# A change to a kernel

A Trainium2 kernel in raw Bass. Each change is traced through the code before it is run; then its result is given, and at the end why.

## The inputs

From the reference program:

~~~python
D_MODEL = 1024
BATCH = 1
SEQ = 256
DEPTH = 4
GRID_W = 64
CTX_LEN = 256
N_MIXERS = 3
N_A = (DEPTH + 2) // 3
N_B = (DEPTH + 1) // 3
N_C = DEPTH // 3
D_FF = 2816
FFN_CONV = 3
A_HEADS = 16
A_KV_HEADS = 4
A_HEAD_DIM = 64
A_WINDOW = 128
A_BLOCK = 128
ROPE_BASE = 10000.0
B_HEADS = 8
B_HEAD_DIM = 128
B_CONV = 3
B_CHUNK = 64
C_HEADS = 4
C_KEY_DIM = 128
C_VAL_DIM = 256
C_GATE_RANK = 16
C_GATE_TAU = 16.0
C_CHUNK = 64
NORM_EPS = 1e-5
DN_ALPHA = (2 * DEPTH) ** 0.25
DN_BETA = (8 * DEPTH) ** -0.25
kernel_name = 'hybrid_interleaved_swa_gdn_gla_prefix_dit'
~~~

The reference program's inputs, by name, type and shape:

~~~text
x: float32 [1, 256, 1024]
c: float32 [1, 1024]
ctx: float32 [1, 256, 1024]
c_ctx: float32 [1024]
ada_w: float32 [4, 1024, 6144]
ada_b: float32 [4, 6144]
ln_g: float32 [4, 2, 1024]
ln_b: float32 [4, 2, 1024]
ffn_w_up: float32 [4, 1024, 5632]
ffn_conv_w: float32 [4, 3, 2816]
ffn_conv_b: float32 [4, 2816]
ffn_w_down: float32 [4, 2816, 1024]
attn_w_qkv: float32 [2, 1024, 1536]
attn_sink: float32 [2, 16]
attn_w_o: float32 [2, 1024, 1024]
gdn_w_in: float32 [1, 1024, 4128]
gdn_conv_w: float32 [1, 3, 3072]
gdn_a_log: float32 [1, 2, 8]
gdn_dt_bias: float32 [1, 2, 8]
gdn_norm_w: float32 [1, 128]
gdn_w_o: float32 [1, 1024, 1024]
gla_w_in: float32 [1, 1024, 3104]
gla_w_gate2: float32 [1, 2, 16, 512]
gla_gate_b: float32 [1, 2, 512]
gla_norm_w: float32 [1, 256]
gla_w_o: float32 [1, 1024, 1024]
~~~

## The kernel

This version passes the check below. Parts that the changes do not touch are left out, as marked.

~~~python
from contextlib import ExitStack, contextmanager
import numpy as np
import concourse.bass as bass
from concourse import mybir
ALU = mybir.AluOpType
ACT = mybir.ActivationFunctionType
AX = mybir.AxisListType
F32 = mybir.dt.float32
F32R = mybir.dt.float32r
U8 = mybir.dt.uint8
P = 128
D = 1024
KT = D // P
CTX = 256
SEQ = 256
TOK = CTX + SEQ
TT = TOK // P
DEPTH = 4
LAYERS = 4
D_FF = 2816
FT = D_FF // P
EPS = 1e-5
ALPHA = (2 * DEPTH) ** 0.25
# ... lines 24 to 31 stand in the diff
A_Q = A_HEADS * A_HD
A_SCALE = A_HD ** -0.5
# ... lines 34 to 44 left out
CONVW = lambda l, tap: 3 * P + (l * 3 + tap) * FT
CONVB = lambda l: 3 * P + DEPTH * 3 * FT + l * FT
CVEC = 3 * P + DEPTH * 4 * FT
# ... lines 48 to 50 left out
ROWT = 7
ROWS = (96, 96, 128, 128, 128, 112, 75)
STAT = ((4, 5), (0, 1))
K_ID, K_ONE, K_MEAN, K_TRI, K_TRIB, K_STR, K_STRB, K_ROT, K_AM = [P * i for i in range(9)]
# ... lines 55 to 61 stand in the diff
    c[:, K_ID:K_ID + P] = np.eye(P)
    c[:, K_ONE:K_ONE + P] = 1
    c[:, K_MEAN:K_MEAN + P] = 1.0 / D
# ... lines 65 to 81 left out
    c[:, K_COS:K_COS + SEQ] = np.cos(ang).T[i % half]
    c[:, K_SIN:K_SIN + SEQ] = np.sin(ang).T[i % half]
# ... lines 84 to 89 stand in the diff
        m[:, n], m[:, NL + n] = up, up.T
    m[:, 2 * NL] = np.eye(P)
    return c, m.reshape(P, -1)
class Engine:
    def __init__(self, eng, own, gate):
        self.eng, self.own, self.gate = eng, own, gate
        self.at, self.turn = {}, None
    def skip(self, sem, n=1):
        k = sem.name
        self.at[k] = self.at.get(k, 0) + n
    def next(self, sem, n=1):
        self.skip(sem, n)
        v = self.at[sem.name]
        return v if self.turn is None else v + self.turn[0] * self.turn[1][sem.name]
    def step(self):
        self.skip(self.own)
        return 1
    def count(self):
        return self.next(self.own, 0)
    def stand(self):
        if self.turn is not None:
            self.eng.sem_inc(self.gate, 1)
    @contextmanager
    def loop(self, n, per):
        per = {s.name: k for s, k in per.items()}
        before = dict(self.at)
# ... lines 116 to 123 left out
def build(nc, a, out):
    with ExitStack() as ctx:
        top = [nc.sbuf_base + (-nc.sbuf_base) % 64]
        def sb(name, shape, dt=F32, at=None):
            size = int(np.prod(shape[1:])) * (1 if dt == U8 else 4)
            if at is None:
                at = top[0]
                top[0] += (size + 63) // 64 * 64
            assert at + size <= nc.sbuf_usable_end, (name, at + size)
            return nc.alloc_sbuf_tensor_at(name, shape, dt, offset=at)
        sem = lambda n: ctx.enter_context(nc.semaphore(n))
        bank = [ctx.enter_context(nc.psum_tensor(f"bank{i}", [P, 512], F32)) for i in range(8)]
        con = sb("con", [P, K_N])
        msk = sb("msk", [P, 2 * NL + 1, P], U8)
        vec = sb("vec", [P, ROWT * P])
# ... lines 139 to 145 stand in the diff
        w_lo = sb("w_lo", [P, 4, PIECE], F32R)
        U0 = top[0]
# ... lines 148 to 150 left out
        ada_w = sb("ada_w", [P, 2, UNIT])
        ada_0 = sb("ada_0", [P, ADA_SLOTS, UNIT], at=U0)
# ... lines 153 to 159 stand in the diff
        warm = sb("warm", [P, 1])
        gdp = sb("gdp", [P, 2, 2 * B_HEADS])
# ... lines 162 to 165 left out
        xin = sb("xin", [P, TT, D], at=AR0)
        rows = sb("rows", [P, ROWT, P], at=AR0 + TT * D * 4)
        msk_f = sb("msk_f", [P, 2 * NL + 1, P], at=AR0 + (TT * D + ROWT * P) * 4)
        xout = sb("xout", [P, 2, D], at=AR0)
        g = sb("g", [P, FT, TOK], at=AR0)
        gs_hi = sb("gs_hi", [P, 4, TOK], F32R, at=AR0 + FT * K4)
        gs_lo = sb("gs_lo", [P, 4, TOK], F32R, at=AR0 + (FT + 4) * K4)
        cv = sb("cv", [P, 2, TOK], at=AR0 + (FT + 8) * K4)
# ... lines 174 to 195 left out
        bt = [[sb(f"b{n}{d}", [P, 4, P], at=U0 + (7 * d + i) * K4) for i, n in enumerate(("D", "E", "AT", "NL", "T", "TT", "A"))]
              for d in range(2)]
# ... lines 198 to 208 left out
        cS = sb("cS", [P, C_HEADS, C_VD], at=LN0)
        cF = sb("cF", [P, 2, TOK], at=LN0 + 2 * K4)
        cb = sb("cb", [P, 2, TOK], at=LN0 + 4 * K4)
        clow = sb("clow", [33, TOK], at=LN0)
        cw2 = sb("cw2", [33, 2 * C_K], at=LN0 + K4)
        clg = sb("clg", [P, 3, TOK], at=LN0 + 3 * K4)
        ctw = sb("ctw", [P, KT, C_TAIL], at=LN0 + 6 * K4)
        clt = sb("clt", [P, P], at=LN0 + 6 * K4 + 1024)
        cel = sb("cel", [P, C_HEADS, TT], at=LN0 + 6 * K4 + 1536)
# ... lines 218 to 220 left out
        w_split = sem("piece_split")
# ... lines 222 to 229 stand in the diff
        st_ready = sem("silu_c_ready")
# ... lines 231 to 241 left out
        u_ready = sem("u_ready")
# ... lines 243 to 314 left out
        own = {e: sem(f"{e}_step") for e in ("sp", "act", "pe", "dve", "pool")}
        gates = {e: sem(f"{e}_turn") for e in ("sp", "act", "pe", "dve", "pool")}
# ... lines 317 to 334 left out
        toks = lambda l: slice(CTX if last(l) else 0, TOK)
        seqs = lambda l: (1,) if last(l) else (0, 1)
        half = lambda s: slice(s * CTX, s * CTX + 256)
        ident = con[:, K_ID:K_ID + P]
# ... lines 339 to 345 stand in the diff
            sp = Engine(eng, own["sp"], gates["sp"])
            unit = [0]
            def load(src, ks=KT):
                s = unit[0] % 2
                if unit[0] >= 2:
                    eng.wait_ge(w_split, sp.next(w_split, 4))
                    sp.stand()
                dst = w_raw[:, s, :].rearrange("p (k n) -> p k n", k=ks)
                eng.dma_start(dst, src).then_inc(w_loaded[s], 16)
# ... lines 355 to 362 stand in the diff
            for n, w in enumerate((a["gdn_a_log"], a["gdn_dt_bias"])):
# ... lines 364 to 373 left out
            for t, r0, src in small:
                eng.dma_start(rows[r0:r0 + src.shape[0], t, :], src).then_inc(s_con, 16)
            eng.dma_start(xin[:, 0:2, :], a["ctx"][0].rearrange("(t p) d -> p t d", p=P)).then_inc(s_in, 16)
            eng.dma_start(xin[:, 2:4, :], a["x"][0].rearrange("(t p) d -> p t d", p=P)).then_inc(s_in, 16)
# ... lines 378 to 384 stand in the diff
                    sp.skip(u_ready, 2 * KT)
                if KIND[l] == "attn":
                    for n in range(6):
                        load(column(a["attn_w_qkv"][slot], n * 256))
                    wo = a["attn_w_o"][slot]
                if l == 0:
                    eng.wait_ge(ada_done, sp.next(ada_done, ADA_SLOTS))
                    load_ada(ADA_FIRST)
                    load_ada(ADA_FIRST + 1)
                    for n in range(2):
                        load(column(wo, n * 256))
                    for n in range(ADA_FIRST + 2, ADA_UNITS):
                        load_ada(n)
                if KIND[l] == "gdn":
# ... lines 399 to 401 left out
                    eng.wait_ge(u_ready, sp.next(u_ready, KT))
# ... lines 403 to 407 left out
                if KIND[l] == "gla":
# ... lines 409 to 411 left out
                    eng.wait_ge(w2_zero, sp.next(w2_zero))
# ... lines 413 to 432 left out
            for t in range(2):
                eng.wait_ge(x_out, sp.next(x_out))
# ... lines 435 to 437 left out
        def _(eng):
            pool = Engine(eng, own["pool"], gates["pool"])
            unit = [0]
            def split(n=1):
                for _ in range(n):
# ... lines 443 to 445 left out
                    for q in range(4):
# ... lines 447 to 449 left out
                        src = w_raw[:, s, q * PIECE:(q + 1) * PIECE]
                        eng.tensor_scalar(w_hi[:, q, :], src, 1.0, 0.0, ALU.mult, ALU.add).then_inc(pool.own, pool.step())
                        eng.wait_ge(pool.own, pool.count())
                        pool.stand()
                        eng.tensor_tensor(w_lo[:, q, :], src, w_hi[:, q, :].bitcast(F32), ALU.subtract).then_inc(w_split, 1)
                    unit[0] += 1
            def new_x(l, w):
                for t in range(KT):
                    eng.wait_ge(uhi_ready, pool.next(uhi_ready))
                    T = toks(l)
                    eng.tensor_scalar(x[:, t, T], x[:, t, T], vec[:, LNG(l, w, t):LNG(l, w, t) + 1],
                                      vec[:, LNB(l, w, t):LNB(l, w, t) + 1], ALU.mult, ALU.add).then_inc(x_ready, 1)
# ... lines 462 to 482 left out
            def linear_attention():
                for d in range(2):
                    for n in range(C_HEADS * (NL + 2)):
                        h, v = divmod(n, NL + 2)
                        eng.wait_ge(f_ready, pool.next(f_ready))
                        if (d, n) == (0, 0):
                            eng.memset(cqf[:], 0.0).then_inc(pool.own, pool.step())
                            eng.memset(ckf[:], 0.0).then_inc(pool.own, pool.step())
                            eng.wait_ge(pool.own, pool.count())
# ... lines 492 to 529 left out
        def _(eng):
            act = Engine(eng, own["act"], gates["act"])
            def make_u(l_aff, w, l):
                S = toks(l)
# ... lines 534 to 546 left out
            def attention(l):
                slot, T = l // 3, toks(l)
                qts = range(T.start // P, TT)
                for n in range(5):
                    eng.wait_ge(w_done, act.next(w_done, 4))
                    for m in range(2):
                        b = bank[(n % 2) * 2 + m]
                        dst, S = (aq[:, 2 * n + m, T], T) if n < 4 else (ak[:, m, :], slice(0, TOK))
# ... lines 555 to 595 left out
            def delta_net():
                tail_hi()
                for n in range(13):
                    if n < 12:
# ... lines 600 to 606 left out
                        for m in range(2):
                            j = 2 * n + m
                            eng.wait_ge(conv_done, act.next(conv_done))
                            dst = (bq, bk, bo)[j // 8][:, j % 8, :]
# ... lines 611 to 615 left out
                    if 1 <= n <= 8:
                        for m in range(2):
                            eng.wait_ge(ss_ready, act.next(ss_ready))
                            eng.activation(brn[:, m, :], bank[4 + m][:], ACT.Sqrt, bias=con[:, K_COL + 1:K_COL + 2]).then_inc(rt_ready, 1)
                    if n < 8:
                        eng.wait_ge(act.own, act.count())
# ... lines 622 to 631 left out
                eng.wait_ge(act.own, act.count())
# ... lines 633 to 665 left out
            def linear_attention():
# ... lines 667 to 680 left out
                for i in range(8):
# ... lines 682 to 686 left out
                    eng.wait_ge(act.own, act.count())
                    eng.activation(r, r, ACT.Exp, scale=-1.0).then_inc(act.own, act.step())
                    eng.wait_ge(act.own, act.count())
                    eng.activation(r, r, ACT.Ln, bias=1.0).then_inc(l1_ready, 1)
                eng.wait_ge(la_ready, act.next(la_ready, 3))
                for d in range(2):
                    for n in range(C_HEADS * (NL + 2)):
                        h, v = divmod(n, NL + 2)
                        B, F = cb[:, h % 2, :], cF[:, n % 2, :]
                        if v == 0:
                            eng.wait_ge(cum_ready, act.next(cum_ready))
                            if (d, h) > (0, 1):
                                eng.wait_ge(act.own, act.count())
# ... lines 700 to 714 left out
            def head_finish(o, gate, heads, dim):
                for i in range(len(heads) + 2):
                    if 0 <= i - 1 < len(heads):
# ... lines 718 to 721 left out
                        eng.activation(sq[:, j % 2, :], bank[4 + j % 2][:], ACT.Sqrt, bias=con[:, K_COL + 2:K_COL + 3],
# ... lines 723 to 726 left out
                    if i - 2 >= 0:
                        for t in heads[i - 2]:
                            eng.wait_ge(og2_ready, act.next(og2_ready))
# ... lines 730 to 737 stand in the diff
                    eng.wait_ge(c_ready, act.next(c_ready))
# ... lines 739 to 741 left out
                act.skip(sq_used, 3)
                eng.wait_ge(act.own, act.count())
                eng.activation(warm[:], con[:, K_COL:K_COL + 1], ACT.Sqrt).then_inc(act.own, act.step())
# ... lines 745 to 751 stand in the diff
            for l in range(LAYERS):
                T = toks(l)
# ... lines 754 to 758 left out
                if KIND[l] == "gla":
                    act.skip(st_upd, 16)
                    linear_attention()
                    head_finish(co, cg, [(2 * h, 2 * h + 1) for h in range(C_HEADS)], C_VD)
# ... lines 763 to 781 stand in the diff
                    eng.wait_ge(w_done, act.next(w_done, 4))
                    act.stand()
                    for m in range(2):
                        f = i * 2 + m
                        eng.activation(cv[:, m, T], bank[m][:, T], ACT.Identity,
# ... lines 787 to 812 stand in the diff
                        act.stand()
                    eng.activation(gs_hi[:, slot, T], gf, ACT.Copy).then_inc(gs_h, 1)
                eng.wait_ge(g_done, act.next(g_done, 2))
                act.skip(g_done, -2)
                for f in range(4):
                    g_hi(f, g[:, f, T], False)
                with act.loop(4, {w_done: 8}) as i:
                    for j in range(4):
                        g_hi(j, g[:, bass.ds(i * 4 + 4 + j, 1), T].rearrange("p a n -> p (a n)"), True)
                for f in range(20, FT):
                    g_hi(f % 4, g[:, f, T], True)
                act.skip(w_done, 8)
# ... lines 825 to 829 left out
        def _(eng):
            pe = Engine(eng, own["pe"], gates["pe"])
            ada_n = [0]
# ... lines 833 to 855 left out
            def attention(l):
                slot, T = l // 3, toks(l)
                qts = range(T.start // P, TT)
                def rotate(t, src):
                    if t >= 2:
                        eng.wait_ge(rot_used, pe.next(rot_used))
                    eng.matmul(bank[4 + t % 2][:, 0:SEQ], con[:, K_ROT:K_ROT + P], src, start=True, stop=True).then_inc(rot_ready, 1)
                for n in range(5):
                    column_unit(u_hi, u_lo, (0, 1) if n % 2 == 0 else (2, 3), T if n < 4 else slice(0, TOK),
                                first=u_tile if n == 0 else None)
# ... lines 866 to 877 left out
                for i in range(len(items) + 3):
# ... lines 879 to 900 left out
                    if 0 <= i - 3:
# ... lines 902 to 908 left out
                        for kt in range(n):
                            mm = eng.matmul(bank[4 + t % 2][r:r + 64, qt * P:(qt + 1) * P], av[:, kt, h // 4 * 64:h // 4 * 64 + 64],
# ... lines 911 to 922 stand in the diff
            def tail_unit():
# ... lines 924 to 939 left out
            def linear_attention():
# ... lines 941 to 975 left out
                for d in range(2):
                    for n in range(C_HEADS * (NL + 2)):
# ... lines 978 to 985 left out
                        for t in range(TT):
                            tk = slice(t * P, (t + 1) * P)
                            dst = bank[n % 2][:, tk]
# ... lines 989 to 1019 left out
            def delta_net():
                for n in range(16 + 2):
# ... lines 1022 to 1027 left out
                    if 1 <= n <= 8:
                        for m in range(2):
# ... lines 1030 to 1032 left out
                            eng.matmul(bank[4 + m][:], ones, bsq[:, m, :], start=True, stop=True).then_inc(ss_ready, 1)
# ... lines 1034 to 1053 left out
                eng.matmul(bank[5][:, 64:128], ones, b_g[:].rearrange("p t h -> p (t h)"), start=True, stop=True).then_inc(gc_ready, 1)
                eng.wait_ge(sm_b, pe.next(sm_b, 2))
                mask_tri = (K_TRI, K_TRIB)
                for s in range(TT):
                    for hg in range(2):
# ... lines 1059 to 1118 left out
                        for d in range(2):
# ... lines 1120 to 1130 left out
                            for b in range(4):
                                mm = eng.matmul(bank[3 * d + 2][:, b * P:(b + 1) * P], NLm[:, b, :], Dm[:, b, :], start=True, stop=True)
# ... lines 1133 to 1158 stand in the diff
                mm = eng.matmul(bank[STAT[w][0]][:, S], meanw, x[:, t, S], start=(t == 0), stop=(t == KT - 1))
                if t == KT - 1:
                    mm.then_inc(mean_ready, 1)
            def variance_sums(l, w):
                S = toks(l)
# ... lines 1164 to 1168 left out
            def u_tile(k):
                if k not in seen:
                    seen.add(k)
                    eng.wait_ge(u_ready, pe.next(u_ready))
# ... lines 1173 to 1182 left out
                    mm = eng.transpose(bank[t][:, j * P:(j + 1) * P], xin[:, j, t * P:(t + 1) * P], ident)
                mm.then_inc(xt_done, 1)
# ... lines 1185 to 1191 stand in the diff
                if KIND[l] == "attn":
# ... lines 1193 to 1210 left out
                more = l + 1 < LAYERS
                if l == 0:
# ... lines 1213 to 1240 stand in the diff
                def down_unit(slots, start, stop):
                    for q in range(4):
                        eng.wait_ge(w_split, pe.next(w_split))
                        pe.stand()
                        if q % 2 == 0:
                            eng.wait_ge(gs_ready, pe.next(gs_ready))
                            pe.stand()
# ... lines 1248 to 1269 left out
        def _(eng):
            dve = Engine(eng, own["dve"], gates["dve"])
            def modulation(l, parts=range(6)):
                J = slice(parts[0] * KT, (parts[-1] + 1) * KT)
                b = vec[:, ADAB(l, J.start):ADAB(l, J.stop)].unsqueeze(2).to_broadcast([P, J.stop - J.start, 2])
                src = bank[6][:, 2 * J.start:2 * J.stop].rearrange("p (j s) -> p j s", s=2)
                eng.tensor_tensor(mod[:, l, J], src, b, ALU.add).then_inc(dve.own, dve.step())
                eng.wait_ge(dve.own, dve.count())
                part = lambda n: mod[:, l, n * KT:(n + 1) * KT, :]
                for w in range(2):
# ... lines 1280 to 1284 left out
                    eng.tensor_scalar(scale, part(3 * w + 1), 1.0, None, ALU.add).then_inc(dve.own, dve.step())
# ... lines 1286 to 1291 left out
                    eng.wait_ge(dve.own, dve.count())
                    eng.tensor_tensor(shift, scale, bias, ALU.mult).then_inc(dve.own, dve.step())
                    eng.wait_ge(dve.own, dve.count())
                    eng.tensor_tensor(shift, shift, part(3 * w), ALU.add).then_inc(dve.own, dve.step())
                    eng.tensor_tensor(scale, scale, gain, ALU.mult).then_inc(dve.own, dve.step())
                eng.wait_ge(dve.own, dve.count())
                eng.sem_inc(mod_ready, 1)
            def u_low(l, t):
                S = toks(l)
                eng.wait_ge(uhi_ready, dve.next(uhi_ready))
                eng.tensor_tensor(u_lo[:, t, S], u32[:, t % 2, S], u_hi[:, t, S].bitcast(F32), ALU.subtract).then_inc(u_ready, 1)
            def residual(l, w, t, b):
                for s in seqs(l):
                    ins = eng.scalar_tensor_tensor(x[:, t, half(s)], bank[b][:, half(s)], gat[:, l, w, t, s:s + 1],
# ... lines 1306 to 1332 stand in the diff
                cos, sin = con[:, K_COS:K_COS + SEQ], con[:, K_SIN:K_SIN + SEQ]
                for t in range(10):
# ... lines 1335 to 1338 left out
                    eng.wait_ge(dve.own, dve.count())
                    eng.wait_ge(rot_used, dve.next(rot_used))
                    eng.tensor_tensor(v, v, art[:, t % 2, :], ALU.add).then_inc(rope_done, 1)
# ... lines 1342 to 1347 left out
                for i in range(len(items) + 4):
                    if i < len(items):
# ... lines 1350 to 1353 left out
                        eng.wait_ge(dve.own, dve.count())
                        eng.tensor_scalar(nm, mx, -A_SCALE, nsink[:, slot, h:h + 1], ALU.mult, ALU.min).then_inc(nm_ready, 1)
                    if 0 <= i - 1 < len(items):
# ... lines 1357 to 1360 left out
                        eng.tensor_tensor(rec, es, total, ALU.add).then_inc(dve.own, dve.step())
                        eng.wait_ge(dve.own, dve.count())
                        eng.reciprocal(rec, rec).then_inc(dve.own, dve.step())
                        eng.wait_ge(dve.own, dve.count())
                        eng.tensor_scalar(pj, pj, rec, None, ALU.mult).then_inc(p_ready, 1)
                    if i >= 4 and (i - 3) % per_pair == 0:
                        t = (i - 3) // per_pair - 1
# ... lines 1368 to 1379 stand in the diff
                eng.tensor_tensor(tw_lo[:], tw[:], tw_hi[:].bitcast(F32), ALU.subtract).then_inc(tail_ready, 1)
            def conv(cb, b, w0, w2, S):
                v3 = lambda t, lo, hi: t.rearrange("p (s n) -> p s n", s=2)[:, S[0]:S[-1] + 1, lo:hi]
                eng.scalar_tensor_tensor(v3(cb, 1, 256), v3(b, 0, 255), w0, v3(cb, 1, 256), ALU.mult, ALU.add).then_inc(dve.own, dve.step())
                eng.wait_ge(dve.own, dve.count())
                eng.scalar_tensor_tensor(v3(cb, 0, 255), v3(b, 1, 256), w2, v3(cb, 0, 255), ALU.mult, ALU.add).then_inc(conv_done, 1)
            def delta_net():
                tail_low()
                for n in range(14):
                    if n < 12:
                        for m in range(2):
                            j = 2 * n + m
                            eng.wait_ge(conv_c, dve.next(conv_c))
                            conv(bc[:, m, :], bank[(n % 2) * 2 + m][:], vec[:, GDNCW(0) + j:GDNCW(0) + j + 1],
                                 vec[:, GDNCW(2) + j:GDNCW(2) + j + 1], (0, 1))
                    if 1 <= n <= 8:
                        for m in range(2):
# ... lines 1397 to 1399 left out
                            eng.wait_ge(dve.own, dve.count())
# ... lines 1401 to 1403 left out
                    if n >= 10:
                        for m in range(2):
                            dst = bv[:, :, 2 * (n - 2) + m - 16, :]
                            eng.wait_ge(tr_ready, dve.next(tr_ready))
                            eng.tensor_copy(dst, bank[6 + m][:].rearrange("p (t n) -> p t n", t=TT)).then_inc(tr_used, 1)
# ... lines 1409 to 1412 left out
                eng.tensor_tensor(b_x[:], raw[:, :, H2:], dt, ALU.add).then_inc(dve.own, dve.step())
                eng.tensor_copy(b_beta[:], raw[:, :, 0:H2]).then_inc(dve.own, dve.step())
                eng.memset(bS[:], 0.0).then_inc(dve.own, dve.step())
                eng.wait_ge(dve.own, dve.count())
                eng.scalar_tensor_tensor(b_ax[:], b_x[:], -1.0, b_x[:], ALU.mult, ALU.max).then_inc(sm_a, 1)
                eng.wait_ge(sm_b, dve.next(sm_b))
                eng.scalar_tensor_tensor(b_g[:], b_x[:], 0.0, b_ln[:], ALU.max, ALU.add).then_inc(dve.own, dve.step())
                eng.wait_ge(dve.own, dve.count())
                ea = gdp[:, 0, :].unsqueeze(1).to_broadcast([P, TT, H2])
                eng.tensor_tensor(b_g[:], b_g[:], ea, ALU.mult).then_inc(dve.own, dve.step())
                eng.wait_ge(dve.own, dve.count())
# ... lines 1424 to 1428 left out
                eng.wait_ge(dve.own, dve.count())
                eng.tensor_tensor(b_kd[:], v4(bank[5][:, 64:128]), b_ngc[:], ALU.add).then_inc(sm_a, 1)
# ... lines 1431 to 1433 left out
                for s in range(TT):
                    for hg in range(2):
# ... lines 1436 to 1438 left out
                        for d in range(2):
# ... lines 1440 to 1443 left out
                            eng.tensor_tensor(Dm[:], quad(bank[3 * d][:]), b_ngc[:, tl, c0:c0 + 4].unsqueeze(2).to_broadcast([P, 4, P]),
                                              ALU.add).then_inc(d0_ready, 1)
# ... lines 1446 to 1501 left out
                        for d in range(2):
                            tl = s if d == 0 else s ^ 1
                            dst = bo[:, hs, tl * P:(tl + 1) * P]
# ... lines 1505 to 1519 left out
            def linear_attention():
# ... lines 1521 to 1540 left out
                for d in range(2):
                    eng.memset(cS[:], 0.0).then_inc(dve.own, dve.step())
                    for n in range(stages + 2):
                        if n < stages:
# ... lines 1545 to 1550 left out
                            if v == 0:
                                eng.wait_ge(cb_ready, dve.next(cb_ready))
                                eng.sem_inc(dx_ready, 1)
# ... lines 1554 to 1564 left out
                        if n >= 2:
                            h, v = divmod(n - 2, NL + 2)
                            src = bank[n % 2][:].rearrange("p (t n) -> p t n", t=TT)
                            dst = cAT[:, h, :].rearrange("p (t n) -> p t n", t=TT)
# ... lines 1569 to 1581 left out
                    for s in range(TT):
                        tl = s if d == 0 else s ^ 1
                        for hp in range(2):
                            dst = co[:, 4 * hp:4 * hp + 4, tl * P:(tl + 1) * P]
                            src = bank[4 + hp][:].rearrange("p (a b) -> p a b", a=4)
                            eng.wait_ge(od_ready, dve.next(od_ready))
                            if d == 0:
                                eng.tensor_copy(dst, src).then_inc(bo_ready, 1)
                            else:
                                eng.tensor_tensor(dst, dst, src, ALU.add).then_inc(bo_ready, 1)
# ... lines 1592 to 1602 left out
            def head_finish(o, gate, heads, nw):
                for i in range(len(heads) + 1):
                    if i < len(heads):
# ... lines 1606 to 1608 left out
                        eng.wait_ge(dve.own, dve.count())
# ... lines 1610 to 1620 left out
            def norm(l, w, final=False):
                S = toks(l)
# ... lines 1623 to 1628 left out
                eng.wait_ge(dve.own, dve.count())
                for t in range(KT + 1):
                    if t < KT:
                        ins = eng.tensor_tensor(x[:, t, S], x[:, t, S], rstd[:, S], ALU.mult)
                        ins.then_inc(own["dve"] if final else xh_ready, 1)
                        if final:
# ... lines 1635 to 1640 stand in the diff
            eng.sem_inc(g_done, 2)
            for t in range(ROWT):
                eng.wait_ge(rows_t, dve.next(rows_t))
                eng.tensor_copy(vec[:, t * P:t * P + ROWS[t]], bank[t][:, 0:ROWS[t]]).then_inc(vec_ready, 1)
# ... lines 1645 to 1651 stand in the diff
                if t < KT:
                    eng.sem_inc(xh_ready, 1)
                if t >= 1:
                    u_low(0, t - 1)
            for l in range(LAYERS):
                T = toks(l)
# ... lines 1658 to 1664 stand in the diff
                    head_finish(bo, bg, [(h,) for h in range(B_HEADS)], GDNNW)
# ... lines 1666 to 1674 left out
                norm(l, 0)
# ... lines 1676 to 1689 stand in the diff
                        f = i * 2 + m
                        w0, w2 = (vec[:, bass.ds(f + CONVW(l, tap), 1)] for tap in (0, 2))
                        S = seqs(l)
                        v3 = lambda t, lo, hi: t.rearrange("p (s n) -> p s n", s=2)[:, S[0]:S[-1] + 1, lo:hi]
                        eng.scalar_tensor_tensor(v3(cv[:, m, :], 1, 256), v3(bank[m][:], 0, 255), w0,
                                                          v3(cv[:, m, :], 1, 256), ALU.mult, ALU.add).then_inc(dve.own, dve.step())
                        eng.wait_ge(dve.own, dve.count())
# ... lines 1697 to 1704 stand in the diff
                        eng.wait_ge(silu_done, dve.next(silu_done))
# ... lines 1706 to 1713 stand in the diff
                dve.skip(g_done, -2)
                def g_lo(slot, gf):
                    eng.wait_ge(gs_h, dve.next(gs_h))
                    dve.stand()
                    eng.tensor_tensor(gs_lo[:, slot, T], gf, gs_hi[:, slot, T].bitcast(F32), ALU.subtract).then_inc(gs_ready, 1)
                for f in range(4):
                    g_lo(f, g[:, f, T])
                with dve.loop(4, {gs_h: 4}) as i:
                    for j in range(4):
                        g_lo(j, g[:, bass.ds(i * 4 + 4 + j, 1), T].rearrange("p a n -> p (a n)"))
                for f in range(20, FT):
# ... lines 1725 to 1730 left out
            S = slice(CTX, TOK)
            eng.wait_ge(dve.own, dve.count())
            l = LAYERS - 1
            for t in range(KT):
                eng.tensor_scalar(x[:, t, S], x[:, t, S], vec[:, LNG(l, 1, t):LNG(l, 1, t) + 1],
                                  vec[:, LNB(l, 1, t):LNB(l, 1, t) + 1], ALU.mult, ALU.add).then_inc(x_fin, 1)
# ... lines 1737 to 1757 left out
~~~

## The check

Each version is built for the chip and then run in the instruction-level simulator with its race detector on. The run must end, and the outputs must be finite and agree with the reference within bounds. A version can fail by a data race, a semaphore race, a deadlock, NaN or inf, wrong values, a read of memory that it has not written, or a refusal by the build. The simulator fills memory that was never written with NaN and refuses most reads of bytes that still belong to an earlier tile. The race detector takes semaphore waits and drains, with what follows from them, as order. Queue order serves between TensorE's matmuls and transposes, except in the row-tile case below; on another engine it does not order a compute instruction's write after an earlier compute instruction's read, whatever the distance. It also counts as data races, when nothing orders them, two engines on one PSUM bank and 32-partition quadrant, reads included; two matmuls from different row tiles of one tiling mode into one bank and quadrant; and two Pool instructions in which different Q7 cores both read or both write the same 16 partitions, the cores being counted from each operand's start partition. A wait on an engine's compute instruction covers its earlier compute instructions. Most reads of SBUF or PSUM bytes last written under another tensor's name are refused, padding included.

## Change 1, to the kernel above

~~~diff
--- before.py
+++ after.py
@@ -24,8 +24,10 @@
 MOD = 6 * KT
 UNIT = KT * 256
 PIECE = UNIT // 4
-ADA_UNITS = 6 * D // 256
-ADA_FIRST = 2 * D // 256
+ADA_N = 512
+ADA_BLOCKS = 6 * D // ADA_N
+ADA_UNITS = 2 * ADA_BLOCKS
+ADA_FIRST = 2 * (2 * D // ADA_N)
 ADA_SLOTS = 6
 NEG = -1e30
 A_HEADS, A_KV, A_HD = 16, 4, 64
@@ -55,7 +57,8 @@
 K_COS = K_AM + 2 * P
 K_SIN = K_COS + SEQ
 K_COL = K_SIN + SEQ
-K_N = K_COL + 4
+K_SEL = K_COL + 4
+K_N = K_SEL + 2
 def constants():
     i = np.arange(P)
     c = np.zeros((P, K_N), np.float32)
@@ -84,6 +87,8 @@
     c[:, K_COL] = EPS / ALPHA ** 2
     c[:, K_COL + 1] = 1e-6
     c[:, K_COL + 2] = EPS
+    for n in range(2):
+        c[:, K_SEL + n] = i % 32 == n
     m = np.zeros((P, 2 * NL + 1, P), np.float32)
     for n, b in enumerate(LEVELS):
         up = (i[:, None] // (2 * b) == i // (2 * b)) & (i[:, None] % (2 * b) < b) & (i % (2 * b) >= b)
@@ -139,7 +144,8 @@
         mod = sb("mod", [P, DEPTH, MOD, 2])
         aff = sb("aff", [P, DEPTH, 4, KT, 2])
         gat = sb("gat", [P, DEPTH, 2, KT, 2])
-        sT = sb("sT", [P, KT, 2])
+        sT = sb("sT", [P, KT, 32])
+        arow = sb("arow", [P, ADA_N])
         x = sb("x", [P, KT, TOK])
         w_raw = sb("w_raw", [P, 2, UNIT])
         w_hi = sb("w_hi", [P, 4, PIECE], F32R)
@@ -153,7 +159,6 @@
         LN0 = top[0]
         sq = sb("sq", [P, 4, TOK])
         u32 = sb("u32", [P, 2, TOK])
-        acc = sb("acc", [P, 2, 2, 256], at=LN0 + 4 * 2048)
         rstd = sb("rstd", [P, TOK])
         sink = sb("sink", [P, 2, A_HEADS])
         nsink = sb("nsink", [P, 2, A_HEADS])
@@ -222,8 +227,10 @@
         w_done = sem("piece_multiplied")
         ada_loaded = [sem("ada_loaded_0"), sem("ada_loaded_1")]
         ada_0_loaded = [sem(f"ada_0_loaded_{i}") for i in range(ADA_SLOTS)]
-        ada_summed = sem("ada_products_summed")
         ada_done = sem("ada_multiplied")
+        ada_copied = sem("ada_rows_copied")
+        ada_turned = sem("ada_columns_ready")
+        st_zero = sem("silu_c_cleared")
         mod_ready = sem("modulation_ready")
         rows_t = sem("rows_transposed")
         vec_ready = sem("vectors_ready")
@@ -339,7 +346,8 @@
         ones = con[:, K_ONE:K_ONE + P]
         meanw = con[:, K_MEAN:K_MEAN + P]
         column = lambda W, c: W[:, c:c + 256].rearrange("(k p) n -> p k n", p=P)
-        k8 = lambda t: t.rearrange("p (k n) -> p k n", k=KT)
+        k4 = lambda t: t.rearrange("p (k n) -> p k n", k=4)
+        ada_half = lambda l, h, c: a["ada_w"][l][h * 512:(h + 1) * 512, c].rearrange("(k p) n -> p k n", p=P)
         block = ctx.enter_context(nc.Block())
         @block.sync
         def _(eng):
@@ -355,8 +363,9 @@
                 unit[0] += 1
             def load_ada(n):
                 if n >= ADA_FIRST + 2:
-                    eng.wait_ge(ada_summed, sp.next(ada_summed, 2))
-                eng.dma_start(k8(ada_w[:, n % 2, :]), column(a["ada_w"][0], n * 256)).then_inc(ada_loaded[n % 2], 16)
+                    eng.wait_ge(ada_done, sp.next(ada_done))
+                src = ada_half(0, n % 2, slice(n // 2 * ADA_N, (n // 2 + 1) * ADA_N))
+                eng.dma_start(k4(ada_w[:, n % 2, :]), src).then_inc(ada_loaded[n % 2], 16)
             eng.dma_start(con[:], a["consts"]).then_inc(s_con, 16)
             eng.dma_start(sink[:].rearrange("p a b -> p (a b)"),
                           a["attn_sink"].rearrange("(o s) h -> o (s h)", o=1).to_broadcast([P, 2 * A_HEADS])).then_inc(s_con, 16)
@@ -378,7 +387,8 @@
             for n in range(ADA_FIRST):
                 if n >= ADA_SLOTS:
                     eng.wait_ge(ada_done, sp.next(ada_done))
-                eng.dma_start(k8(ada_0[:, n % ADA_SLOTS, :]), column(a["ada_w"][0], n * 256)).then_inc(ada_0_loaded[n % ADA_SLOTS], 16)
+                src = ada_half(0, n % 2, slice(n // 2 * ADA_N, (n // 2 + 1) * ADA_N))
+                eng.dma_start(k4(ada_0[:, n % ADA_SLOTS, :]), src).then_inc(ada_0_loaded[n % ADA_SLOTS], 16)
             for l in range(LAYERS):
                 slot = l // 3
                 if l > 0:
@@ -730,8 +740,7 @@
                             eng.activation(u_hi[:, t, :], o[:, t, :], ACT.Copy).then_inc(oh_ready, 1)
                 eng.wait_ge(og_ready, act.next(og_ready, 2))
             def load_ada(l, slot, c):
-                src = a["ada_w"][l][:, bass.ds(c, 256)].rearrange("(k p) n -> p k n", p=P)
-                eng.dma_start(k8(ada_w[:, slot, :]), src).then_inc(ada_loaded[slot], 16)
+                eng.dma_start(k4(ada_w[:, slot, :]), ada_half(l, slot, bass.ds(c, ADA_N))).then_inc(ada_loaded[slot], 16)
             def norm_stats(l, w):
                 S = toks(l)
                 for t in range(KT):
@@ -745,7 +754,8 @@
                 eng.wait_ge(var_ready, act.next(var_ready))
                 eng.activation(rstd[:, S], bank[STAT[w][1]][:, S], ACT.Sqrt, bias=con[:, K_COL:K_COL + 1]).then_inc(std_ready, 1)
             eng.wait_ge(vec_ready, act.next(vec_ready, ROWT))
-            eng.activation(sT[:].rearrange("p k s -> p s k"), vec[:, CVEC:CVEC + 16].rearrange("p (s k) -> p s k", s=2),
+            eng.wait_ge(st_zero, act.next(st_zero))
+            eng.activation(sT[:, :, 0:2].rearrange("p k s -> p s k"), vec[:, CVEC:CVEC + 16].rearrange("p (s k) -> p s k", s=2),
                            ACT.Silu).then_inc(st_ready, 1)
             eng.wait_ge(mod_ready, act.next(mod_ready))
             make_u(0, 0, 0)
@@ -763,19 +773,18 @@
                 act.skip(w_done, 16)
                 more = l + 1 < LAYERS
                 if more:
-                    eng.wait_ge(ada_done, act.next(ada_done, ADA_UNITS))
                     if l == 0:
-                        act.skip(ada_summed, 2 * (ADA_UNITS - ADA_FIRST))
+                        eng.wait_ge(ada_done, act.next(ada_done, ADA_UNITS))
                     load_ada(l + 1, 0, 0)
-                    load_ada(l + 1, 1, 256)
+                    load_ada(l + 1, 1, 0)
                 norm_stats(l, 0)
                 if l == 0:
                     eng.wait_ge(mod_ready, act.next(mod_ready))
                 make_u(l, 1, l)
                 if more:
                     for n in range(2):
-                        eng.wait_ge(ada_done, ADA_UNITS * (l + 1) + n + 1)
-                        load_ada(l + 1, n, 512 + n * 256)
+                        eng.wait_ge(ada_done, act.next(ada_done))
+                        load_ada(l + 1, n, ADA_N)
                 def up_pair(i, load):
                     eng.wait_ge(g_done, act.next(g_done, 2))
                     act.stand()
@@ -787,26 +796,26 @@
                                        bias=vec[:, bass.ds(f + CONVB(l), 1)],
                                        scale=vec[:, bass.ds(f + CONVW(l, 1), 1)]).then_inc(conv_c, 1)
                     if load:
-                        eng.wait_ge(ada_summed, act.next(ada_summed, 2))
+                        eng.wait_ge(ada_done, act.next(ada_done))
                         act.stand()
-                        load_ada(l + 1, 0, i * 512 + 1024)
+                        load_ada(l + 1, 0, i * ADA_N + 2 * ADA_N)
                     for m in range(2):
                         eng.wait_ge(conv_done, act.next(conv_done))
                         act.stand()
                         eng.activation(cv[:, m, T], cv[:, m, T], ACT.Silu).then_inc(silu_done, 1)
                     if load:
-                        eng.wait_ge(ada_summed, act.next(ada_summed, 2))
+                        eng.wait_ge(ada_done, act.next(ada_done))
                         act.stand()
-                        load_ada(l + 1, 1, i * 512 + 1280)
+                        load_ada(l + 1, 1, i * ADA_N + 2 * ADA_N)
                     act.skip(w_done, 4)
                 per = {w_done: 8, conv_done: 2, g_done: 2}
                 if more:
-                    per[ada_summed] = 4
+                    per[ada_done] = 2
                 with act.loop(FT // 2 - 1, per) as i:
                     up_pair(i, more)
                 up_pair(FT // 2 - 1, False)
                 if more:
-                    act.skip(ada_summed, 4)
+                    act.skip(ada_done, 2)
                 def g_hi(slot, gf, wait):
                     if wait:
                         eng.wait_ge(w_done, act.next(w_done, 2))
@@ -911,12 +920,14 @@
                                             apt[:, j % 2, kt * P:(kt + 1) * P], start=(kt == 0), stop=(kt == n - 1))
                         mm.then_inc(pv_done, 1)
                     if l == 0 and i % 4 == 2 and i >= 6:
+                        n = ADA_FIRST + i // 4 - 1
                         if i == 6:
                             eng.wait_ge(mod_ready, pe.next(mod_ready))
-                        ada_sum(2 * (ADA_FIRST + i // 4 - 1), (i // 4 - 1) % 2)
+                        elif n % 2 == 0:
+                            ada_turn(n // 2 - 1)
+                        ada_unit(n % 2, ada_w, n % 2, ada_loaded[n % 2])
                 if l == 0:
-                    for n in range(2):
-                        pe.skip(ada_loaded[n], 16 * (ADA_UNITS - ADA_FIRST) // 2)
+                    ada_turn(ADA_BLOCKS - 1)
                 eng.wait_ge(o_ready, pe.next(o_ready, 2))
                 pe.skip(rot_used, 2)
                 pe.skip(exp_done, 2)
@@ -1133,26 +1144,21 @@
                             mm.then_inc(s_done, 1)
                 eng.wait_ge(bo_ready, pe.next(bo_ready, 2))
                 eng.wait_ge(st_upd, pe.next(st_upd, 2))
-            def ada_unit(j0, ring=ada_w):
-                s = ada_n[0] % (2 if ring is ada_w else ADA_SLOTS)
-                loaded = (ada_loaded if ring is ada_w else ada_0_loaded)[s]
+            def ada_unit(h, ring, slot, loaded):
                 eng.wait_ge(loaded, pe.next(loaded, 16))
                 pe.stand()
-                for m in range(2):
-                    dst = bank[6][:, bass.ds((j0 + m) * 2, 2)] if not isinstance(j0, int) else bank[6][:, (j0 + m) * 2:(j0 + m) * 2 + 2]
-                    for k in range(KT):
-                        mm = eng.matmul(dst, ring[:, s, k * 256 + m * P:k * 256 + (m + 1) * P], sT[:, k, :],
-                                        start=(k == 0), stop=(k == KT - 1))
+                for j in range(4):
+                    mm = eng.matmul(bank[7][32 * j:32 * j + 32, :], sT[:, 4 * h + j, :], ring[:, slot, j * ADA_N:(j + 1) * ADA_N],
+                                    start=(h == 0), stop=(h == 1))
                 mm.then_inc(ada_done, 1)
-                ada_n[0] += 1
-            def ada_sum(j0, slot):
-                eng.wait_ge(ada_summed, pe.next(ada_summed, 2))
+            def ada_turn(n):
+                eng.wait_ge(ada_copied, pe.next(ada_copied))
                 pe.stand()
-                for m in range(2):
-                    for q in range(2):
-                        mm = eng.matmul(bank[6][:, bass.ds((j0 + m) * 2 + q, 1)], acc[:, slot, q, m * P:(m + 1) * P],
-                                        ones[:, 0:1], start=True, stop=True)
-                mm.then_inc(ada_done, 1)
+                for m in range(4):
+                    j = n * 4 + m
+                    dst = bank[6][:, j * 2:j * 2 + 2] if isinstance(n, int) else bank[6][:, bass.ds(j * 2, 2)]
+                    mm = eng.matmul(dst, arow[:, m * P:(m + 1) * P], con[:, K_SEL:K_SEL + 2], start=True, stop=True)
+                mm.then_inc(ada_turned, 1)
             def mean_sum(l, w, t):
                 eng.wait_ge(r_ready, pe.next(r_ready))
                 S = toks(l)
@@ -1185,7 +1191,10 @@
             eng.wait_ge(xt_copied, pe.next(xt_copied, KT))
             eng.wait_ge(st_ready, pe.next(st_ready))
             for n in range(ADA_FIRST):
-                ada_unit(2 * n, ada_0)
+                if n >= 2 and n % 2 == 0:
+                    ada_turn(n // 2 - 1)
+                ada_unit(n % 2, ada_0, n % ADA_SLOTS, ada_0_loaded[n % ADA_SLOTS])
+            ada_turn(ADA_FIRST // 2 - 1)
             for l in range(LAYERS):
                 T = toks(l)
                 seen.clear()
@@ -1213,28 +1222,27 @@
                     eng.wait_ge(mod_ready, pe.next(mod_ready))
                 if more:
                     for n in range(2):
-                        ada_unit(2 * n)
+                        ada_unit(n, ada_w, n, ada_loaded[n])
                 def up_pair(i, first=None):
                     column_unit(u_hi, u_lo, (0, 1), T, first=first)
-                    if more and first is None:
-                        ada_sum(i * 4 + 2, 1)
+                    if more:
+                        ada_turn(i)
+                        ada_unit(0, ada_w, 0, ada_loaded[0])
                     eng.wait_ge(g_done, pe.next(g_done, 2))
                     pe.stand()
                     column_unit(u_hi, u_lo, (2, 3), T)
                     if more:
-                        ada_sum(i * 4 + 4, 0)
+                        ada_unit(1, ada_w, 1, ada_loaded[1])
                     eng.wait_ge(conv_done, pe.next(conv_done, 2))
                     pe.stand()
                 up_pair(0, u_tile)
                 per = {w_split: 8, conv_done: 2, g_done: 2}
                 if more:
-                    per[ada_summed] = 4
+                    per = {**per, ada_copied: 1, ada_loaded[0]: 16, ada_loaded[1]: 16}
                 with pe.loop(FT // 2 - 1, per) as i:
                     up_pair(i + 1)
                 if more:
-                    ada_sum(2 * ADA_UNITS - 2, 1)
-                    for n in range(2):
-                        pe.skip(ada_loaded[n], 16 * (FT // 2))
+                    ada_turn(ADA_BLOCKS - 1)
                     eng.wait_ge(mod_ready, pe.next(mod_ready))
                 eng.wait_ge(g_done, pe.next(g_done, 2))
                 pe.skip(g_done, -2)
@@ -1306,27 +1314,13 @@
                                                    x[:, t, half(s)], ALU.mult, ALU.add)
                     if s == 1:
                         ins.then_inc(r_ready, 1)
-            def ada_products(s, ks=range(KT), free=True):
-                if ks[0] == 0:
-                    eng.wait_ge(ada_loaded[s], dve.next(ada_loaded[s], 16))
+            def ada_copy(first=False):
+                eng.wait_ge(ada_done, dve.next(ada_done, 2))
+                dve.stand()
+                if not first:
+                    eng.wait_ge(ada_turned, dve.next(ada_turned))
                     dve.stand()
-                    if free:
-                        eng.wait_ge(ada_done, dve.next(ada_done))
-                        dve.stand()
-                for k in ks:
-                    if k > 0:
-                        eng.wait_ge(dve.own, dve.count())
-                        dve.stand()
-                    for q in range(2):
-                        wk, c = ada_w[:, s, k * 256:(k + 1) * 256], sT[:, k, q:q + 1]
-                        if k == 0:
-                            eng.tensor_scalar(acc[:, s, q, :], wk, c, None, ALU.mult).then_inc(dve.own, dve.step())
-                        elif k < KT - 1:
-                            eng.scalar_tensor_tensor(acc[:, s, q, :], wk, c, acc[:, s, q, :],
-                                                     ALU.mult, ALU.add).then_inc(dve.own, dve.step())
-                        else:
-                            eng.scalar_tensor_tensor(acc[:, s, q, :], wk, c, acc[:, s, q, :],
-                                                     ALU.mult, ALU.add).then_inc(ada_summed, 1)
+                eng.tensor_copy(arow[:], bank[7][:]).then_inc(ada_copied, 1)
             def attention(l):
                 slot, T = l // 3, toks(l)
                 qts = range(T.start // P, TT)
@@ -1368,12 +1362,8 @@
                         eng.wait_ge(oh_ready, dve.next(oh_ready))
                         eng.tensor_tensor(u_lo[:, t, T], bank[4 + t % 2][:, T], u_hi[:, t, T].bitcast(F32),
                                           ALU.subtract).then_inc(o_ready, 1)
-                    if l == 0 and i < 4 * (ADA_UNITS - ADA_FIRST):
-                        if i == 0:
-                            eng.wait_ge(u_ready, KT)
-                            eng.sem_inc(gates["dve"], 1)
-                        n, k = divmod(i, 4)
-                        ada_products(n % 2, range(2 * k, 2 * k + 2), n >= 2)
+                    if l == 0 and i % 8 == 3 and i >= 11:
+                        ada_copy()
                 eng.wait_ge(rope_done, dve.next(rope_done, 10))
             def tail_low():
                 eng.wait_ge(tail_h, dve.next(tail_h))
@@ -1635,6 +1625,7 @@
                             dve.skip(own["dve"])
                     if t >= 1 and not final:
                         u_low(l, t - 1)
+            eng.memset(sT[:], 0.0).then_inc(st_zero, 1)
             eng.wait_ge(s_con, dve.next(s_con, 16 * 18))
             eng.tensor_copy(msk[:], msk_f[:]).then_inc(dve.own, dve.step())
             eng.tensor_scalar(nsink[:], sink[:], -1.0, None, ALU.mult).then_inc(dve.own, dve.step())
@@ -1645,7 +1636,9 @@
             for t in range(KT):
                 eng.wait_ge(xt_done, dve.next(xt_done))
                 eng.tensor_copy(x[:, t, :], bank[t][:]).then_inc(xt_copied, 1)
-            eng.wait_ge(ada_done, dve.next(ada_done, ADA_FIRST))
+            for n in range(ADA_FIRST // 2):
+                ada_copy(n == 0)
+            eng.wait_ge(ada_turned, dve.next(ada_turned))
             modulation(0, range(2))
             eng.wait_ge(xt_copied, dve.next(xt_copied, KT))
             for t in range(KT + 1):
@@ -1658,7 +1651,7 @@
                 if KIND[l] == "attn":
                     attention(l)
                 if l == 0:
-                    eng.wait_ge(ada_done, dve.next(ada_done, 2))
+                    eng.wait_ge(ada_turned, dve.next(ada_turned))
                     modulation(0, range(2, 6))
                 if KIND[l] == "gdn":
                     delta_net()
@@ -1676,14 +1669,9 @@
                 more = l + 1 < LAYERS
                 per = {conv_c: 2, silu_done: 2, w_done: 8, own["dve"]: 2}
                 if more:
-                    eng.wait_ge(u_ready, KT * (2 * l + 2))
-                    eng.sem_inc(gates["dve"], 1)
-                    for n in range(2):
-                        dve.skip(ada_loaded[n], 16)
-                    per = {**per, own["dve"]: 2 + 4 * (KT - 1), ada_loaded[0]: 16, ada_loaded[1]: 16, ada_done: 2}
+                    ada_copy(True)
+                    per = {**per, ada_done: 2, ada_turned: 1}
                 with dve.loop(FT // 2, per) as i:
-                    if more:
-                        ada_products(0)
                     for m in range(2):
                         eng.wait_ge(conv_c, dve.next(conv_c))
                         dve.stand()
@@ -1697,8 +1685,6 @@
                         dve.stand()
                         eng.scalar_tensor_tensor(v3(cv[:, m, :], 0, 255), v3(bank[m][:], 1, 256), w2,
                                                  v3(cv[:, m, :], 0, 255), ALU.mult, ALU.add).then_inc(conv_done, 1)
-                    if more:
-                        ada_products(1)
                     eng.wait_ge(w_done, dve.next(w_done, 8))
                     dve.stand()
                     for m in range(2):
@@ -1706,8 +1692,10 @@
                         dve.stand()
                         eng.tensor_tensor(g[:, bass.ds(i * 2 + m, 1), T].rearrange("p a n -> p (a n)"), cv[:, m, T],
                                           bank[2 + m][:, T], ALU.mult).then_inc(g_done, 1)
+                    if more:
+                        ada_copy()
                 if more:
-                    eng.wait_ge(ada_done, dve.next(ada_done, 2))
+                    eng.wait_ge(ada_turned, dve.next(ada_turned))
                     modulation(l + 1)
                 dve.skip(g_done, FT)
                 eng.wait_ge(g_done, dve.next(g_done, 2))
~~~

### Trace

1. The diff in order.
 - Constants: `ADA_N = 512`, so `ADA_BLOCKS` = 12, `ADA_UNITS` = 24, `ADA_FIRST` = 8. `K_SEL` adds two columns to `con`, with 1 where i % 32 == n.
 - Buffers: `sT` grows to [P, 8, 32], `arow` [P, 512] is new, `acc` goes.
 - Semaphores: `ada_summed` goes; `ada_copied`, `ada_turned`, `st_zero` come.
 - SP: loads become half blocks of 4 k-tiles by 512 columns, paced by `ada_done`.
 - ACT: `load_ada`, the wait on `st_zero`, and FFN loads paced by `ada_done`.
 - PE attention: `ada_unit` and `ada_turn` replace `ada_sum`. `ada_unit` writes bank 7 in four quadrants; `ada_turn` writes bank 6.
 - PE start and FFN: turns and units are interleaved.
 - DVE: `ada_copy` (bank 7 to `arow`) replaces `ada_products`; the memset of `sT`; copies at the start, in attention and in the FFN loop; waits on `ada_turned` before `modulation`.

2. Arithmetic. Unit (block, h) loads rows h*512 to h*512+511 as four k-tiles, and tile j uses `sT[:, 4 * h + j, :]`, which is k-tile 4h+j. Output quadrant j is partitions 32j to 32j+31 and 512 fp32 columns, one full bank. `start=(h == 0)` clears that quadrant only; the Trainium skill's PSUM page puts the zero region at bank by written quadrants, so the four groups do not disturb each other. The turn multiplies `arow[:, m*128:...]` by the selector, adding partitions s, 32+s, 64+s and 96+s into column 2j+s of bank 6. That is the layout `modulation` reads.

3. Is all of `sT` written before PE reads it? `eng.memset(sT[:], 0.0).then_inc(st_zero, 1)` covers all 32 columns, ACT waits on it before writing `sT[:, :, 0:2]`, and PE waits on `st_ready`. The unused rows are therefore zero products. `arow` is written in full by `eng.tensor_copy(arow[:], bank[7][:])` before `ada_copied` lets PE read it. Operands are fp32 in SBUF and outputs start at 0, 32, 64 or 96, which are legal column tiles.

4. Space: `sT` adds 960 bytes, `arow` 2048 and `con` 8 per partition. The total cannot be formed because allocation lines are left out; the growth is about 3 KB.

5. SP pacing. Units 6 and 7 wait for `ada_done` 1 and 2. At l == 0 the next six reach 8, freeing `ada_0`. Units 8 and 9 load at once; unit 10 waits for 9, the end of unit 8 in the same slot; unit 23 waits for 22. Each slot is reused only after its matmuls.

6. Start-up on PE: units 0, 1, turn 0, units 2, 3, turn 1, units 4, 5, turn 2, units 6, 7, turn 3. Each turn waits for `ada_copied` 1, 2, 3, 4, so bank 7 is read before the next block starts there. The earlier x transposes in banks 6 and 7 are closed by the wait `xt_copied` for KT. `ada_turned` stands at 4 afterwards.

7. Start-up on DVE: `ada_copy(n == 0)` for n = 0 to 3. Copy 0 waits for `ada_done` 2 and skips the turn wait. Copies 1, 2, 3 wait for `ada_done` 4, 6, 8 and `ada_turned` 1, 2, 3. Then `eng.wait_ge(ada_turned, dve.next(ada_turned))` waits for 4, and `modulation(0, range(2))` follows. All four turns are reachable, so this phase ends, with DVE's own record of `ada_turned` at 4.

8. Attention at l == 0 on PE. The old DVE schedule of 64 steps and a 16-unit count fit 64 items, so i runs 0 to 66. Units come at i = 6, 10, ..., 66, giving n = 8 to 23. At i = 6 PE waits for `mod_ready`. At i = 10 unit 9 ends block 4, and `ada_done` is 10. At i = 14, n = 10 is even, so `ada_turn(4)` runs first: `eng.wait_ge(ada_copied, pe.next(ada_copied))` asks for 5.

9. Attention on DVE. `if l == 0 and i % 8 == 3 and i >= 11: ada_copy()` first fires at i = 11, for block 4. Its first wait asks for `ada_done` 10, which is met. `first` is False, so does the second wait ask for a turn already made? `dve.next(ada_turned)` moves the record from 4 to 5. The fifth increment of `ada_turned` belongs to turn 4, at PE i = 14, which itself waits for `ada_copied` 5. That fifth copy is the instruction behind this DVE wait.

10. Could some line lower the record or raise the semaphore elsewhere? `ada_turned` is a new name, so unprinted unchanged lines cannot hold it, and no printed hunk has `dve.skip(ada_turned, -1)`. `self.turn` is None here, so `next` returns the plain 5. The only increment is `mm.then_inc(ada_turned, 1)`. The end of the phase agrees: eight copies ask for 5 to 12, and the wait before `modulation(0, range(2, 6))` asks for 13, while layer 0 has 12 turns in all. The cycle is closed.

11. The FFN loop, for comparison: `ada_copy(True)` takes the first block after a `modulation`, eleven loop copies add 11, and the final wait adds the twelfth. There the count matches 12 turns. The flag is missing only in attention.

12. Bank 7 during attention: the score and transpose bank lines are left out, so a clash there cannot be read. Besides the units and turns, the printed banks in that loop are 4 and 5, for the products.

13. Weighing: the start-up data flow and its ordering hold, and space shows no visible overrun. The wait for `ada_turned` 5 on DVE against `ada_copied` 5 on PE is certain on every schedule, and it comes in the first layer's attention. The forecast is a hang, with DVE at i = 11 and PE no further than i = 14.

Verdict before the run: it deadlocks (chance of passing: 3 in 100).

### Result

The version deadlocked.

~~~text
DeadlockException: Deadlock detected!
simulate(): machine quiescent with 28 timeline(s) still parked — deadlock:
  core 0 I-16195: parked on SemWait { wait: SyncWait { sync_type: semaphore, id: 116, ant_name: Some("ada_columns_ready"), wait_mode: sem_ge_imm, wait_value: Some(5), wait_reg: None }, receive_overhead_ns: 7 }
  core 0 I-200: parked on SemWait { wait: SyncWait { sync_type: semaphore, id: 114, ant_name: Some("ada_multiplied"), wait_mode: sem_ge_imm, wait_value: Some(11), wait_reg: None }, receive_overhead_ns: 0 }
  core 0 I-2619: parked on SemWait { wait: SyncWait { sync_type: semaphore, id: 222, ant_name: Some("maximum_ready"), wait_mode: sem_ge_imm, wait_value: Some(13), wait_reg: None }, receive_overhead_ns: 8 }
[cut]
~~~

## Trying a fix

Steps 9 to 11 found it: `ada_columns_ready` parked at 5 is the wait in DVE's attention copy for turn 4. `ada_multiplied` at 11 fits SP's load of unit 12. A repair must pass `first` for block 4 only; later copies keep their waits.

~~~diff
--- before.py
+++ after.py
@@ -1364,5 +1364,5 @@
                                           ALU.subtract).then_inc(o_ready, 1)
                     if l == 0 and i % 8 == 3 and i >= 11:
-                        ada_copy()
+                        ada_copy(i == 11)
                 eng.wait_ge(rope_done, dve.next(rope_done, 10))
             def tail_low():
~~~

The copy at i = 11 needs only `ada_done` 10; turn 3 was already awaited before `modulation`, so `arow` is free. The seven later copies ask for `ada_turned` 5 to 11 and the final wait for 12, all of which PE makes. In the FFN the counts close at 12 per layer. The remaining risk is a use of bank 7 in left-out attention lines, or a race in the loops that the deadlock hid. Chance of passing: 83 in 100.

The patched version passed the check.

The pass confirms that this one argument was the only fault that stopped this run, and that neither bank 7 in attention nor the FFN loops held another within the check; the patched version was not run on a chip. The patch cures the fault: it removes a wait for a turn that could not yet be made, orders nothing more and gives up no part of the change. The first calls at start-up and in the FFN already pass the flag.

## Why change 1 failed

The deciding rule is in the code: `first` has to be true for each copy that follows a wait which has already consumed the last turn. The old attention code had this exemption: `ada_products(n % 2, range(2 * k, 2 * k + 2), n >= 2)` left out the wait on PE for the first two units. A chip would hang too, since these are plain semaphore waits.

The trace in hindsight. The forecast of a deadlock was right. Steps 9 and 10 decided it. The recount agrees: units at i = 6 to 66 are 16, blocks 4 to 11 give eight copies, and the unrepaired waits run from 5 to 13 against 12 turns. The 64 items of step 8 were inferred from the old schedule, their definition being left out. Step 4 could not form the space total and step 12 could not read bank 7 in attention; the patched version, with the same buffers and bank use, settles both for this check.

To carry over. When a helper pairs a "consumer finished" wait with a flag for the first call, count waits against increments at every place where a phase restarts after another wait has already consumed the last increment.
